# A change to a kernel

A Trainium2 kernel in Tile. Each change is traced through the code before it is run; then its result is given, and at the end why.

## The inputs

From the reference program:

~~~python
D_MODEL = 1024
BATCH = 1
SEQ = 512
DEPTH = 1
N_MEM = 256
EPS = 1e-6
MLSTM_HEADS = 4
MLSTM_HEAD_DIM = D_MODEL // MLSTM_HEADS
MLSTM_DIM = MLSTM_HEADS * MLSTM_HEAD_DIM
MLSTM_CHUNK = 128
CONV_WIDTH = 4
SGU_GROUPS = 8
SGU_GROUP_DIM = D_MODEL // SGU_GROUPS
SGU_DIM = SGU_GROUPS * SGU_GROUP_DIM
SGU_CHUNK = 128
N_BRANCH = 2
IN_WIDTHS = (2 * MLSTM_DIM, MLSTM_DIM, MLSTM_DIM, MLSTM_HEADS, MLSTM_HEADS, SGU_DIM, SGU_DIM, N_BRANCH * D_MODEL)
IN_DIM = sum(IN_WIDTHS)
SPLIT_POINTS = tuple(int(s) for s in np.cumsum(IN_WIDTHS)[:-1])
XATTN_HEADS = 4
XATTN_HEAD_DIM = D_MODEL // XATTN_HEADS
XATTN_DIM = XATTN_HEADS * XATTN_HEAD_DIM
MOE_GROUPS = 4
EXPERTS_PER_GROUP = 8
N_EXPERTS = MOE_GROUPS * EXPERTS_PER_GROUP
MOE_TOPK = 2
EXPERT_FF = D_MODEL // 2
MOE_BLOCK = 128
kernel_name = 'hybrid_mlstm_sgu_xattn_hmoe'
~~~

The reference program's inputs, by name, type and shape:

~~~text
x: float32 [1, 512, 1024]
mem: float32 [1, 256, 1024]
norm_mix_g: float32 [1, 1024]
w_in: float32 [1, 1024, 8200]
b_gate: float32 [1, 2048]
b_if: float32 [1, 8]
conv_w: float32 [1, 4, 2048]
conv_b: float32 [1, 2048]
mh_norm_g: float32 [1, 1024]
sgu_norm_g: float32 [1, 1024]
w_s: float32 [1, 8, 128, 128]
b_s: float32 [1, 8, 128]
w_out: float32 [1, 1024, 1024]
norm_x_g: float32 [1, 1024]
norm_mem_g: float32 [1, 1024]
w_xq: float32 [1, 1024, 1024]
w_xkv: float32 [1, 1024, 2048]
w_xo: float32 [1, 1024, 1024]
norm_moe_g: float32 [1, 1024]
w_rg: float32 [1, 1024, 4]
b_rg: float32 [1, 4]
w_re: float32 [1, 1024, 32]
b_re: float32 [1, 32]
w1: float32 [1, 32, 1024, 512]
w3: float32 [1, 32, 1024, 512]
w2: float32 [1, 32, 512, 1024]
norm_f_g: float32 [1024]
~~~

## The kernel

This version passes the check below. Parts that the changes do not touch are left out, as marked.

~~~python
from collections import deque
from contextlib import ExitStack
import numpy as np
import concourse.bass as bass
import concourse.tile as tile
from concourse import mybir
from concourse._compat import with_exitstack
import concourse._compat as _compat
def _warn_once_fixed(msg, *args, **kwargs):
    pass
_compat.warn_once_per_call_stack = _warn_once_fixed
_compat.log.warn_once_per_call_stack = _warn_once_fixed
try:
    import concourse.bass as _b
    _b.log.warn_once_per_call_stack = _warn_once_fixed
except Exception:
    pass
F32 = mybir.dt.float32
F32R = mybir.dt.float32r
BF = mybir.dt.bfloat16
I32 = mybir.dt.int32
AF = mybir.ActivationFunctionType
OP = mybir.AluOpType
AX = mybir.AxisListType
P = 128
D = 1024
S = 512
T = S // P
NMEM = 256
TM = NMEM // P
H = 4
DH = 256
EPS = 1e-6
NE = 32
FF = 512
CAP = 64
BIG = 1e30
SLOT = 2048
NSLOT = 16
NAMES = {}
@with_exitstack
def trunk(ctx: ExitStack, tc: tile.TileContext, a: dict, out: bass.AP, dbg=None):
    nc = tc.nc
    PE, DV, AC, PO = nc.tensor, nc.vector, nc.scalar, nc.gpsimd
    cst = ctx.enter_context(tc.tile_pool(name="cst", bufs=1))
    big = ctx.enter_context(tc.tile_pool(name="big", bufs=1))
    psp = ctx.enter_context(tc.tile_pool(name="psp", bufs=1, space=bass.MemoryType.PSUM))
    ctx.enter_context(tc.manual_schedule())
    def dump(name, ap):
        if dbg is not None and name in dbg:
            nc.sync.dma_start(dbg[name], ap)
    def view(pool, shape, dt, name, tag, bufs, width):
        free = shape[1:]
        NAMES.setdefault(tag, set()).add(name)
        n = int(np.prod(free))
        t = pool.tile([P, n], dt, name=name, tag=tag, bufs=bufs, padded_shape=[P, width])[0:shape[0]]
        if len(free) == 2:
            t = t.rearrange("p (a b) -> p a b", b=free[1])
        elif len(free) == 3:
            t = t.rearrange("p (a b c) -> p a b c", b=free[1], c=free[2])
        return t
    def slot(shape, dt=F32, name="m8"):
        return view(big, shape, dt, name, "m8", NSLOT, SLOT * (2 if dt == BF else 1))
    def k4(shape, dt=F32, name="k4"):
        return view(big, shape, dt, name, "k4", 6, 1028)
    def k2(shape, dt=F32, name="k2"):
        return view(big, shape, dt, name, "k2", 11, (S + 3) * (2 if dt == BF else 1))
    def sm(shape, dt=F32, name="sm"):
        return view(big, shape, dt, name, "sm", 24, 16)
    def md(shape, dt=F32, name="md"):
        return view(big, shape, dt, name, "md", 8, 128)
    def bank(shape, dt=F32, name="ps"):
        return view(psp, shape, dt, name, "ps", 8, 512)
    def rows(w, r0, n, c0, nc_):
        return w[r0:r0 + n, c0:c0 + nc_].rearrange("(k p) c -> p k c", p=P)
    w_in, w_out, w_xq, w_xkv, w_xo = (a[n][0] for n in ("w_in", "w_out", "w_xq", "w_xkv", "w_xo"))
    x_sb = cst.tile([P, T, D], F32, name="x_sb")
    xr = a["x"][0].rearrange("(t p) d -> p t d", p=P)
    def load_x(t):
        nc.sync.dma_start(x_sb[:, t], xr[:, t])
    load_x(0)
    def bcast(v, n, tl):
        nc.gpsimd.dma_start(tl, bass.AP(tensor=v.tensor, offset=v.offset, ap=[[0, P], [1, n]]))
    def gain(name, src, eng=None):
        g = k4([P, D], name=name)
        (eng or nc.gpsimd).dma_start(g, bass.AP(tensor=src.tensor, offset=src.offset, ap=[[0, P], [1, D]]))
        return g
    g_mix = gain("g_mix", a["norm_mix_g"], nc.scalar)
    ident = cst.tile([P, P], F32, name="ident")
    PO.memset(ident, 0.0)
    PO.affine_select(ident, ident, pattern=[[-1, P]], base=0, channel_multiplier=1,
                     compare_op=OP.not_equal, fill=1.0)
    mhalf = cst.tile([P, 16], F32, name="mhalf")
    PO.memset(mhalf, -0.5)
    class Stream:
        def __init__(self, items):
            self.items, self.raw, self.cut = items, {}, {}
        def load(self, i):
            if i < len(self.items) and i not in self.raw:
                w, r0, c0 = self.items[i]
                t = slot([P, 4, 512], name="raw")
                nc.sync.dma_start(t, rows(w, r0, 512, c0, 512))
                self.raw[i] = t
        def split(self, i):
            if i < len(self.items) and i not in self.cut:
                self.load(i)
                raw = self.raw[i]
                hi = slot([P, 4, 512], F32R, name="whi")
                lo = slot([P, 4, 512], F32R, name="wlo")
                for q in range(2):
                    s = slice(2 * q, 2 * q + 2)
                    AC.copy(hi[:, s], raw[:, s])
                    DV.tensor_sub(lo[:, s], raw[:, s], hi[:, s].bitcast(F32))
                self.cut[i] = (hi, lo)
        def at(self, i):
            self.split(i)
            return self.cut[i]
        def ahead(self, i):
            self.split(i + 1)
            self.load(i + 2)
            self.load(i + 3)
    Q0, V0, O0, I0, U0, SV0, G0 = 0, 2048, 3072, 4096, 4104, 5128, 6152
    order = []
    def blk(w, c0):
        order.extend([(w, 0, c0), (w, 512, c0)])
# ... lines 126 to 146 left out
    def nxt():
        r = ws.at(pos[0])
        pos[0] += 1
        return r
    def ahead():
        ws.ahead(pos[0] - 1)
    side = deque()
    def pump(n=1):
        while n > 0 and side:
            try:
                next(side[0])
                n -= 1
            except StopIteration:
                side.popleft()
    def drain():
        pump(10 ** 6)
    def rstd_of(ssq, n, width):
        m = sm([P, n], name="ms")
        DV.tensor_scalar(m, ssq, 1.0 / width, EPS, op0=OP.mult, op1=OP.add)
        r = sm([P, n], name="rs")
        PO.tensor_tensor(r, m, mhalf[:, :n], op=OP.pow)
        return r
    def norm_tok(src, g, dst):
        ssq = sm([P, 1], name="ssq")
        AC.activation(dst, src, AF.Square, accum_out=ssq)
        r = rstd_of(ssq, 1, D)
        DV.scalar_tensor_tensor(dst, src, r, g, op0=OP.mult, op1=OP.mult)
    def transposed(src, hi, lo, t):
        ps = bank([P, 4, P], name="pT")
        for k in range(4):
            PE.transpose(ps[:, k], src[:, k * P:(k + 1) * P], ident)
        ts = slice(t * P, (t + 1) * P)
        AC.copy(hi[:, :, ts], ps)
        DV.tensor_sub(lo[:, :, ts], ps, hi[:, :, ts].bitcast(F32))
    def xparts(n=S):
        return ([slot([P, 4, n], F32R, name=f"xh{i}") for i in range(2)],
                [slot([P, 4, n], F32R, name=f"xl{i}") for i in range(2)])
    def turn(xs, parts, t):
        for i in range(2):
            transposed(xs[:, i * 512:(i + 1) * 512], parts[0][i], parts[1][i], t)
    def norms(n, src, g, parts):
        xs = None
        for t in range(n + 1):
            new = None
            if t < n:
                new = k4([P, D], name="xs")
                norm_tok(src(t), g, new)
            if xs is not None:
                turn(xs, parts, t - 1)
            xs = new
            yield
    def three(ps, lh, ll, rh, rl, first, last):
        PE.matmul(ps, lh, rh, start=first, stop=False)
        PE.matmul(ps, ll, rh, start=False, stop=False)
        PE.matmul(ps, lh, rl, start=False, stop=last)
    def tok_unit(ps, parts, kh, w, t, first, last):
        hi, lo = w
        ts = slice(t * P, (t + 1) * P)
        for k in range(4):
            three(ps, parts[0][kh][:, k, ts], parts[1][kh][:, k, ts], hi[:, k], lo[:, k],
                  first and k == 0, last and k == 3)
    def block_tok(parts, evac, nt=T, pre=None, pumps=1):
        ps = {}
        for kh in range(2):
# ... lines 211 to 213 left out
            for t in range(nt):
# ... lines 215 to 223 left out
                pump(pumps)
    def block_T(parts, evac, pumps=1):
        ps = {}
        for kh in range(2):
# ... lines 228 to 249 left out
    def norm0(t):
        x0[t] = k4([P, D], name="xs")
        norm_tok(x_sb[:, t], g_mix, x0[t])
    norm0(0)
    ws.split(0)
    vrow = md([88, P], name="vrow")
    nc.scalar.dma_start(vrow[0:64], a["conv_w"][0].rearrange("j (c p) -> (j c) p", p=P))
    nc.scalar.dma_start(vrow[64:80], a["conv_b"][0].rearrange("(c p) -> c p", p=P))
    nc.scalar.dma_start(vrow[80:88], a["b_s"][0])
    vec = cst.tile([P, 88], F32, name="vec")
    wif = cst.tile([P, 8, 8], F32, name="wif")
    nc.scalar.dma_start(wif, w_in[:, I0:I0 + 8].rearrange("(k p) c -> p k c", p=P))
    bif = cst.tile([64, 1], F32, name="bif")
# ... lines 263 to 267 left out
    PO.affine_select(maskbig, maskbig, pattern=[[1, P]], base=0, channel_multiplier=-1,
                     compare_op=OP.is_ge, fill=BIG)
    sel = k2([4, 4, P], name="sel")
    PO.memset(sel, 1.0)
    PO.affine_select(sel, sel, pattern=[[-1, 4], [0, P]], base=0, channel_multiplier=1,
                     compare_op=OP.is_equal, fill=0.0)
    ones_r = md([4, P], name="ones_r")
    PO.memset(ones_r, 1.0)
    def pre0(t):
        if t + 1 < T:
            norm0(t + 1)
        turn(x0[t], xn, t)
# ... lines 280 to 284 left out
    def v_block(hb):
        for hh in range(2):
            vt[2 * hb + hh] = k4([P, T, DH + 1], name="v")
            PO.memset(vt[2 * hb + hh][:, :, DH:DH + 1], 1.0)
        def evac(t, ps):
            for hh in range(2):
                AC.copy(vt[2 * hb + hh][:, t, 0:DH], ps[:, hh * DH:(hh + 1) * DH])
        block_tok(xn, evac, pre=pre0 if hb == 0 else None)
# ... lines 293 to 295 left out
        def evac(m, ps):
            cb = which * 8 + hb * 4 + m
            xp = k2([P, S + 3], name="xp")
            PO.memset(xp[:, 0:3], 0.0)
            AC.copy(xp[:, 3:], ps)
            acc = k2([P, S], name="cacc")
            AC.activation(acc, ps, AF.Identity, bias=vec[:, 64 + cb:65 + cb],
                          scale=vec[:, 48 + cb:49 + cb])
            for j in (2, 1, 0):
                DV.scalar_tensor_tensor(acc, xp[:, j:j + S], vec[:, j * 16 + cb:j * 16 + cb + 1],
                                        acc, op0=OP.mult, op1=OP.add)
            AC.activation(dst[:, m], acc, AF.Silu)
        block_T(xn, evac)
    def if_block():
# ... lines 310 to 317 left out
        ps = bank([P, S], name="pif")
# ... lines 319 to 329 left out
        AC.activation(e, e, AF.Exp, scale=-1.0)
        AC.activation(e, e, AF.Ln, bias=1.0)
        DV.scalar_tensor_tensor(f, f, 0.0, e, op0=OP.min, op1=OP.subtract)
# ... lines 333 to 362 left out
        for n, kk in enumerate(sorted(srcs)):
# ... lines 364 to 366 left out
        cols = cst.tile([P, 14, 4], F32, name="cols")
# ... lines 368 to 376 left out
        for hh in range(2):
# ... lines 378 to 417 left out
    def o_block(hb):
        og[hb] = slot([P, T, 512], name="og")
        def evac(t, ps):
            AC.activation(og[hb][:, t], ps, AF.Sigmoid)
        block_tok(xn, evac)
    def gate_evac(c0, use):
        bg = k2([P, 512], name="bg")
        bcast(a["b_gate"][0, c0:c0 + 512], 512, bg)
        def evac(t, ps):
            z = k2([P, 512], name="gz")
            DV.tensor_tensor(z, ps, bg, op=OP.add)
            AC.activation(z, z, AF.Sigmoid)
            use(t, z)
        return evac
    sgw = {}
    def sgu_prep():
        wsn = slot([P, 8, P], name="wsn")
        nc.gpsimd.dma_start(wsn, a["w_s"][0].rearrange("g t s -> t g s"))
        PO.affine_select(wsn, wsn, pattern=[[0, 8], [-1, P]], base=0, channel_multiplier=1,
                         compare_op=OP.is_ge, fill=0.0)
        sgw["t"] = slot([P, 8, P], name="wsT")
        for _ in range(4):
            yield
        for i in range(2):
            ps = bank([P, 4, P], name="pws")
            for k in range(4):
                PE.transpose(ps[:, k], wsn[:, 4 * i + k], ident)
            AC.copy(sgw["t"][:, 4 * i:4 * i + 4], ps)
            yield
    for hb in range(2):
        if hb == 1:
            side.append(sgu_prep())
        v_block(hb)
        if hb == 0:
            pv_ = bank([P, 88], name="pvec")
            PE.transpose(pv_, vrow, ident[0:88, 0:88])
            AC.copy(vec, pv_)
            g_mh = gain("g_mh", a["mh_norm_g"])
            side.append(if_block())
        qk_block(hb, 0)
        qk_block(hb, 1)
# ... lines 459 to 461 left out
        def use(t, z, hb=hb):
            DV.tensor_mul(og[hb][:, t], og[hb][:, t], z)
# ... lines 464 to 469 left out
    svq = cst.tile([P, 2, T], F32, name="svq")
    def sv_block(hb):
        sv[hb] = slot([P, T, 512], name="sv")
        def evac(t, ps):
            AC.activation(sv[hb][:, t], ps, AF.Gelu_apprx_tanh)
            sq = k2([P, 512], name="sq")
            AC.activation(sq, sv[hb][:, t], AF.Square, accum_out=svq[:, hb, t:t + 1])
        block_tok(xn, evac)
# ... lines 478 to 489 left out
    def u_block(hb):
        ub[hb] = slot([P, T, 512], name="ub")
        def evac(t, ps):
            AC.activation(ub[hb][:, t], ps, AF.Gelu_apprx_tanh)
        block_tok(xn, evac)
    def mix(hb):
        for gl in range(4):
            g = hb * 4 + gl
            gs = slice(gl * P, (gl + 1) * P)
            ps = bank([P, T, P], name="mixp")
            PE.matmul(ps, sgw["t"][:, g], sv[hb][:, :, gs], start=True, stop=True)
            DV.scalar_tensor_tensor(ub[hb][:, :, gs], ps, vec[:, 80 + g:81 + g], ub[hb][:, :, gs],
                                    op0=OP.add, op1=OP.mult)
            yield
# ... lines 504 to 506 left out
        def use(t, z, hb=hb):
            DV.tensor_mul(z, z, ub[hb][:, t])
            DV.tensor_add(ya[hb][:, t], ya[hb][:, t], z)
        block_tok(xn, gate_evac(D + hb * 512, use))
        drain()
    yT = xparts()
    def half_tok(parts, kh, c, pumps=1):
        w = nxt()
        ahead()
        for t in range(T):
            ps = bank([P, 512], name="acc")
            tok_unit(ps, parts, kh, w, t, True, True)
            xs = x_sb[:, t, c * 512:(c + 1) * 512]
            DV.tensor_add(xs, xs, ps)
            pump(pumps)
# ... lines 522 to 525 left out
    def side_y1():
        for t in range(T):
            transposed(ya[1][:, t], yT[0][1], yT[1][1], t)
            yield
# ... lines 530 to 532 left out
    def mem_src(t):
        return mem_sb[t]
# ... lines 535 to 547 left out
    wt = {}
    def half_load(w, r0, nr, name):
        k = nr // P
        t = slot([P, k, 2048 // k], name=name)
        nc.sync.dma_start(t, w(r0, nr))
        return t
    def block_loads(tag, e):
        def of(w):
            if isinstance(e, int):
                return lambda r0, n: w[e, r0:r0 + n].rearrange("(k p) c -> p k c", p=P)
            return lambda r0, n: w[bass.ds(e, 1), r0:r0 + n].rearrange("o (k p) c -> p (o k) c", p=P)
        r = []
        for kh in range(2):
            for n, w in (("1", w1), ("3", w3)):
                r.append(((tag, n, kh), lambda w=w, kh=kh, n=n: half_load(of(w), kh * 512, 512, "we" + n)))
        for kh in range(2):
            r.append(((tag, "2", kh), lambda kh=kh: half_load(of(w2), kh * 256, 256, "we2")))
        return r
    todo = deque()
    for e in range(NE):
        todo.extend(block_loads(e, e))
    dyn = [False]
    def moe_load(n):
        for _ in range(n):
            if not todo and not dyn[0]:
                dyn[0] = True
                todo.extend(block_loads(NE, ov))
            if todo:
                k, f = todo.popleft()
                wt[k] = f()
    kt = slot([P, 8, NMEM], name="kt")
    vm = slot([P, TM, D], name="vm")
    xq_in = xparts()
    def later(f):
        yield
        f()
        yield
    side.append(norms(T, lambda t: x_sb[:, t], g_x, xq_in))
    for c in range(4):
        def evac(t, ps, c=c):
            if c >= 2:
                AC.copy(vm[:, t, (c - 2) * 512:(c - 1) * 512], ps)
                return
            kr = k2([P, 512], name="kr")
            AC.copy(kr, ps)
            def turn_k():
                pt = bank([P, 4, P], name="pT")
                for k in range(4):
                    PE.transpose(pt[:, k], kr[:, k * P:(k + 1) * P], ident)
                DV.tensor_copy(kt[:, 4 * c:4 * c + 4, t * P:(t + 1) * P], pt)
            side.append(later(turn_k))
# ... lines 599 to 601 left out
    oT = xparts()
# ... lines 603 to 625 left out
        def turn_p(hh, tp):
            if tp == 0:
                pTs[hh] = k4([P, TM, S], name="pT_sb")
            pr = prs[hh, tp]
            pt = bank([P, TM, 2, P], name="pT")
            for m in range(TM):
                for tt in range(2):
                    PE.transpose(pt[:, m, tt], pr[:, tt, m * P:(m + 1) * P], ident)
            AC.copy(pTs[hh][:, :, tp * 256:(tp + 1) * 256], pt.rearrange("p m a b -> p m (a b)"))
        def pv(hh, eb):
            h = 2 * hb + hh
            ps = bank([P, S], name="po")
            for m in range(TM):
                PE.matmul(ps, vm[:, m, h * DH + eb * P:h * DH + (eb + 1) * P], pTs[hh][:, m],
                          start=m == 0, stop=m == TM - 1)
            kk = 2 * hh + eb
            AC.copy(oT[0][hb][:, kk], ps)
            DV.tensor_sub(oT[1][hb][:, kk], ps, oT[0][hb][:, kk].bitcast(F32))
        for f, hh, i in ((score, 0, 0), (score, 0, 1), (score, 1, 0), (turn_p, 0, 0), (score, 1, 1),
                         (turn_p, 0, 1), (turn_p, 1, 0), (pv, 0, 0), (turn_p, 1, 1), (pv, 0, 1),
                         (pv, 1, 0), (pv, 1, 1)):
            f(hh, i)
            yield
    for hb in range(2):
        qx[hb] = slot([P, 4, S], name="qx")
        def evac(m, ps, hb=hb):
            AC.copy(qx[hb][:, m], ps)
        block_T(xq_in, evac, pumps=2)
        drain()
        side.append(attn(hb))
    half_tok(oT, 0, 0, pumps=2)
    half_tok(oT, 0, 1, pumps=2)
    drain()
    moe_load(5)
    half_tok(oT, 1, 0)
    moe_load(NSLOT - 12)
    g_moe = gain("g_moe", a["norm_moe_g"])
    wr = cst.tile([P, 8, 36], F32, name="wr")
    nc.gpsimd.dma_start(wr[:, :, 0:4], a["w_rg"][0].rearrange("(k p) c -> p k c", p=P))
    nc.gpsimd.dma_start(wr[:, :, 4:36], a["w_re"][0].rearrange("(k p) c -> p k c", p=P))
    br = cst.tile([P, 36], F32, name="br")
    bcast(a["b_rg"][0], 4, br[:, 0:4])
    bcast(a["b_re"][0], 32, br[:, 4:36])
    io8 = cst.tile([P, 8], F32, name="io8")
    PO.iota(io8, pattern=[[1, 8]], base=-8, channel_multiplier=0, allow_small_or_imprecise_dtypes=True)
    io64 = cst.tile([P, CAP], F32, name="io64")
    PO.iota(io64, pattern=[[1, CAP]], base=0, channel_multiplier=0, allow_small_or_imprecise_dtypes=True)
    io7 = cst.tile([P, 7], F32, name="io7")
    PO.iota(io7, pattern=[[CAP, 7]], base=CAP, channel_multiplier=0, allow_small_or_imprecise_dtypes=True)
    tri = cst.tile([P, P], BF, name="tri")
    PO.memset(tri, 1.0)
    PO.affine_select(tri, tri, pattern=[[1, P]], base=0, channel_multiplier=-1, compare_op=OP.is_gt, fill=0.0)
    identb = cst.tile([P, P], BF, name="identb")
    AC.copy(identb, ident)
    onesb = cst.tile([P, P], BF, name="onesb")
    PO.memset(onesb, 1.0)
    lg = cst.tile([P, T, 36], F32, name="lg")
    x3 = [slot([P, T, D], BF, name=f"x3{i}") for i in range(3)]
    xm, xmT = {}, {}
    def r_norm(t):
        xm[t] = k4([P, D], name="xs")
        norm_tok(x_sb[:, t], g_moe, xm[t])
    def r_turn(t):
        xmT[t] = k4([P, 8, P], name="xT")
        for i in range(2):
            ps = bank([P, 4, P], name="pT")
            for k in range(4):
                PE.transpose(ps[:, k], xm[t][:, (4 * i + k) * P:(4 * i + k + 1) * P], ident)
            if i == 0 or t < T - 1:
                AC.copy(xmT[t][:, 4 * i:4 * i + 4], ps)
            else:
                DV.tensor_copy(xmT[t][:, 4:8], ps)
    def r_logits(t):
        pl = bank([P, 36], name="pl")
        for k in range(8):
            PE.matmul(pl, xmT[t][:, k], wr[:, k], start=k == 0, stop=k == 7)
        DV.tensor_tensor(lg[:, t], pl, br, op=OP.add)
    def r_parts(t):
        AC.copy(x3[0][:, t], xm[t])
        PO.tensor_tensor(xm[t], xm[t], x3[0][:, t], op=OP.subtract)
        AC.copy(x3[1][:, t], xm[t])
        PO.tensor_tensor(x3[2][:, t], xm[t], x3[1][:, t], op=OP.subtract)
    def routing():
        for t in range(T):
            r_norm(t)
            if t >= 1:
                r_turn(t - 1)
            if t >= 2:
                r_logits(t - 2)
            if t == 2:
                r_parts(0)
            yield
    side.append(routing())
    half_tok(oT, 1, 1)
    drain()
    r_parts(1)
    r_logits(T - 2)
    r_turn(T - 1)
    r_logits(T - 1)
    moe_load(4)
    dump("x2", x_sb)
    dump("lg", lg)
    r_parts(2)
    def b2(ap, shape):
        return ap.to_broadcast(shape)
    def first_max(v, n, nm):
        m = sm([P, T, 1], name="mx" + nm)
        DV.tensor_reduce(m, v, axis=AX.X, op=OP.max)
        eq = md([P, T, n], name="eq" + nm)
        DV.tensor_tensor(eq, v, b2(m, [P, T, n]), op=OP.is_equal)
        io = io8[:, None, 0:n].to_broadcast([P, T, n])
        DV.tensor_tensor(eq, eq, io, op=OP.mult)
        ix = sm([P, T, 1], name="ix" + nm)
        DV.tensor_reduce(ix, eq, axis=AX.X, op=OP.min)
        oh = md([P, T, n], name="oh" + nm)
        DV.tensor_tensor(oh, io, b2(ix, [P, T, n]), op=OP.is_equal)
        return m, oh
# ... lines 743 to 745 left out
    DV.tensor_tensor(em, el.rearrange("p t (g e) -> p t g e", g=4),
                     goh[:, :, :, None].to_broadcast([P, T, 4, 8]), op=OP.mult)
    eg = md([P, T, 8], name="eg")
    DV.tensor_reduce(eg, em.rearrange("p t g e -> p t e g"), axis=AX.X, op=OP.add)
    m1, oh1 = first_max(eg, 8, "1")
    r_parts(T - 1)
    eg2 = md([P, T, 8], name="eg2")
    DV.scalar_tensor_tensor(eg2, oh1, -3e38, eg, op0=OP.mult, op1=OP.add)
    m2, oh2 = first_max(eg2, 8, "2")
    def spread(dst, src):
        DV.tensor_tensor(dst.rearrange("p t (g e) -> p t g e", g=4),
                         goh[:, :, :, None].to_broadcast([P, T, 4, 8]),
                         src[:, :, None, :].to_broadcast([P, T, 4, 8]), op=OP.mult)
    ch = md([P, T, 8], name="ch")
    DV.tensor_add(ch, oh1, oh2)
    A = cst.tile([P, T, NE], BF, name="A")
# ... lines 762 to 769 left out
    posm = cst.tile([P, T, NE], F32, name="posm")
    DV.tensor_tensor(posm, pp[:, 0:T], off_, op=OP.add)
    dump("posm", posm)
    def gating():
        ge = md([P, T, 4], name="gexp")
        DV.tensor_tensor(ge, gl, b2(gm, [P, T, 4]), op=OP.subtract)
        AC.activation(ge, ge, AF.Exp)
        gs = sm([P, T, 1], name="gsum")
        DV.tensor_reduce(gs, ge, axis=AX.X, op=OP.add)
        dd = sm([P, T, 1], name="dd")
        DV.tensor_sub(dd, m2, m1)
        AC.activation(dd, dd, AF.Exp)
        den = sm([P, T, 1], name="den")
        DV.scalar_tensor_tensor(den, dd, 1.0, gs, op0=OP.add, op1=OP.mult)
        g1 = sm([P, T, 1], name="g1")
        DV.reciprocal(g1, den)
        g2 = sm([P, T, 1], name="g2")
        DV.tensor_mul(g2, g1, dd)
        gt8 = md([P, T, 8], name="gt8")
        DV.tensor_tensor(gt8, oh1, b2(g1, [P, T, 8]), op=OP.mult)
        gt8b = md([P, T, 8], name="gt8b")
        DV.tensor_tensor(gt8b, oh2, b2(g2, [P, T, 8]), op=OP.mult)
        DV.tensor_add(gt8, gt8, gt8b)
        gate = md([P, T, NE], name="gate")
        spread(gate, gt8)
        for i in range(3):
            DV.tensor_copy(g3[:, :, :, i], gate)
            if i < 2:
                DV.tensor_sub(gate, gate, g3[:, :, :, i])
        nx = k2([P, NE, 7], name="nx")
        cnt = md([P, NE], name="cntf")
        DV.tensor_copy(cnt, pp[:, T])
        DV.tensor_tensor(nx, cnt[:, :, None].to_broadcast([P, NE, 7]),
                         io7[:, None, :].to_broadcast([P, NE, 7]), op=OP.is_gt)
        nxr = md([P, NE], name="nxr")
        DV.tensor_reduce(nxr, nx, axis=AX.X, op=OP.add)
        one = md([P, NE], name="one")
        PO.memset(one, 1.0)
        DV.tensor_tensor_scan(cume, one, nxr, 0.0, op0=OP.mult, op1=OP.add)
    g3 = cst.tile([P, T, NE, 3], BF, name="g3")
    cume = cst.tile([P, NE], F32, name="cume")
    io32 = cst.tile([P, NE], F32, name="io32")
    PO.iota(io32, pattern=[[1, NE]], base=0, channel_multiplier=0, allow_small_or_imprecise_dtypes=True)
    def over(j, name):
        le = md([P, NE], name="le")
        DV.tensor_scalar(le, cume, j, None, op0=OP.is_le)
        ej = sm([P, 1], name="ej")
        DV.tensor_reduce(ej, le, axis=AX.X, op=OP.add)
        DV.tensor_tensor(le, le, cume, op=OP.mult)
        b = sm([P, 1], name="bj")
        DV.tensor_reduce(b, le, axis=AX.X, op=OP.max)
        DV.tensor_sub(b, b, j)
        DV.tensor_scalar(b, b, float(CAP), -float(CAP), op0=OP.mult, op1=OP.add)
        oe = md([P, NE], name="oe")
        DV.tensor_scalar(oe, io32, ej, None, op0=OP.is_equal)
        ei = cst.tile([P, 1], I32, name="ei" + name)
        DV.tensor_scalar(ei, ej, float(NE - 1), None, op0=OP.min)
        pr = md([P, T, NE], name="opr")
        DV.tensor_tensor(pr, posm, oe[:, None, :].to_broadcast([P, T, NE]), op=OP.mult)
        cur = cst.tile([P, T, 1], F32, name="cur" + name)
        DV.tensor_reduce(cur, pr, axis=AX.X, op=OP.add)
        DV.tensor_scalar(cur, cur, b, None, op0=OP.add)
        gg = cst.tile([P, T, 1, 3], BF, name="gov" + name)
        gp = k2([P, T, 3, NE], name="gp")
        for t in range(T):
            DV.tensor_tensor(gp[:, t], g3[:, t].rearrange("p e q -> p q e"),
                             oe[:, None, :].to_broadcast([P, 3, NE]), op=OP.mult)
        with nc.allow_low_precision("one of the summands is not zero"):
            DV.tensor_reduce(gg[:, :, 0], gp, axis=AX.X, op=OP.add)
        return ei, cur, gg
    def onehot(n, ps_):
        oh = k2([P, T, n, CAP], BF, name="oh")
        for t in range(T):
            DV.tensor_tensor(oh[:, t], io64[:, None, :].to_broadcast([P, n, CAP]),
                             ps_[:, t, :, None].to_broadcast([P, n, CAP]), op=OP.is_equal)
        return oh
    def gather(oh, n, xg, i):
        ps = bank([P, 4, n * CAP], name="pg")
        for k in range(4):
            kk = 4 * i + k
            for t in range(T):
                for q in range(3):
                    PE.matmul(ps[:, k], x3[q][:, t, kk * P:(kk + 1) * P],
                              oh[:, t].rearrange("p n c -> p (n c)"),
                              start=t == 0 and q == 0, stop=t == T - 1 and q == 2)
        if i == 0:
            AC.copy(xg[:, 0:4], ps)
        else:
            DV.tensor_copy(xg[:, 4:8], ps)
    def gates_of(oh, gs_):
        n = len(gs_)
        pg = bank([P, n, 3], name="pgate")
        for i, g in enumerate(gs_):
            for t in range(T):
                PE.matmul(pg[64:128, i], oh[:, t, i], g(t), start=t == 0, stop=t == T - 1)
        gc = sm([P, n], name="gc")
        DV.tensor_reduce(gc[64:128], pg[64:128], axis=AX.X, op=OP.add)
        return gc
    def slots_T(oh, n):
        pt = bank([P, T, P], BF, name="pOT")
        for t in range(T):
            PE.transpose(pt[0:n * CAP, t], oh[:, t].rearrange("p n c -> p (n c)"), identb)
        oT_ = k2([P, T, P], F32R, name="ohT")
        AC.copy(oT_[0:n * CAP], pt[0:n * CAP])
        return oT_
    def up(w, xg, par):
        ps = bank([P, FF], name="h13")
        xs_ = slice(par * CAP, (par + 1) * CAP)
        for k in range(8):
            for i, n in enumerate("13"):
                PE.matmul(ps[i * 64:(i + 1) * 64], xg[:, k, xs_], w[n, k // 4][:, k % 4],
                          start=k == 0, stop=k == 7)
        return ps
    def act(ps, gc):
        si = k2([P, FF], name="si")
        AC.activation(si[64:128], ps[0:64], AF.Silu)
        hh = k2([P, FF], name="hh")
        DV.scalar_tensor_tensor(hh[64:128], ps[64:128], gc, si[64:128], op0=OP.mult, op1=OP.mult)
        return hh
    def turn_h(hh):
        pt = bank([P, 4, 64], name="phT")
        for f in range(4):
            PE.transpose(pt[:, f], hh[64:128, f * P:(f + 1) * P], ident[64:128, 64:128])
        hT = k2([P, 4, 64], name="hT")
        AC.copy(hT, pt)
        return hT
    def down(w, hT):
        po = bank([P, 512], name="po")
        for f in range(4):
            for dh in range(2):
                PE.matmul(po[dh * 64:(dh + 1) * 64], hT[:, f], w["2", f // 2][:, f % 2, dh * 512:(dh + 1) * 512],
                          start=f == 0, stop=f == 3)
        return po
    def parts(po, o_h, o_l, par):
        for dh in range(2):
            d_, s_ = slice(par * 64, par * 64 + 64), slice(dh * 64, dh * 64 + 64)
            cs = slice(dh * 512, (dh + 1) * 512)
            AC.copy(o_h[d_, cs], po[s_])
            DV.tensor_sub(o_l[d_, cs], po[s_], o_h[d_, cs].bitcast(F32))
    def combine(oT_, o_h, o_l, n, ts=range(T)):
        r = slice(0, n * CAP)
        for t in ts:
            for dh in range(2):
                cs = slice(dh * 512, (dh + 1) * 512)
                ps = bank([P, 512], name="pc")
                PE.matmul(ps, oT_[r, t], o_h[r, cs], start=True, stop=False)
                PE.matmul(ps, oT_[r, t], o_l[r, cs], start=False, stop=True)
                DV.tensor_add(x_sb[:, t, cs], x_sb[:, t, cs], ps)
    def of_expert(e):
        return {k[1:]: v for k, v in wt.items() if k[0] == e}
    oh = onehot(2, posm[:, :, 0:2])
    xg = k4([P, 8, 2 * CAP], name="xg")
    gather(oh, 2, xg, 0)
    gather(oh, 2, xg, 1)
    gating()
    jz = sm([P, 1], name="jz")
    PO.memset(jz, 0.0)
    ei, ocur, ogate = over(jz, "0")
    ov = nc.values_load(ei[0:1, 0:1], engines=[mybir.EngineType.SP], min_val=0, max_val=NE - 1)
    gc = None
    late = None
    NB = NE // 2
    for p in range(NB + 1):
        n = 2 if p < NB else 1
        nn = 2 if p + 1 < NB else 1
        for par in range(n):
            e = 2 * p + par
            w = of_expert(e)
            ps = up(w, xg, par)
            moe_load(4)
            if gc is None:
                gc = gates_of(oh, [lambda t, e=e: g3[:, t, e] for e in (0, 1)])
            hh = act(ps, gc[64:128, par:par + 1])
            if par == 0:
                if late:
                    combine(*late, ts=(0, 1))
                hT = turn_h(hh)
                oT_ = slots_T(oh, n)
                if late:
                    combine(*late, ts=(2, 3))
                    late = None
                if p < NB:
                    ohn = onehot(nn, posm[:, :, e + 2:e + 4] if nn == 2 else ocur)
            else:
                xgn = k4([P, 8, nn * CAP], name="xg")
                gather(ohn, nn, xgn, 0)
                hT = turn_h(hh)
                gcn = gates_of(ohn, [lambda t, f=f: g3[:, t, f] for f in (e + 1, e + 2)] if nn == 2
                               else [lambda t: ogate[:, t, 0]])
                gather(ohn, nn, xgn, 1)
            po = down(w, hT)
            moe_load(2)
            if par == 0:
                o_h = k4([P, D], F32R, name="o_h")
                o_l = k4([P, D], F32R, name="o_l")
            parts(po, o_h, o_l, par)
        late = (oT_, o_h, o_l, n)
        if p < NB:
            oh, xg, gc = ohn, xgn, gcn
        if p == NB - 1:
            g_f = gain("g_f", a["norm_f_g"])
    combine(*late)
    total = cst.tile([P, 1], I32, name="total")
    DV.tensor_scalar(total, cume[:, NE - 1:NE], -1.0, 0.0, op0=OP.add, op1=OP.max)
    more = nc.values_load(total[0:1, 0:1], min_val=0, max_val=NE)
    jt = cst.tile([P, 1], F32, name="jt")
    PO.memset(jt, 0.0)
    with tc.For_i(0, more):
        DV.tensor_scalar(jt, jt, 1.0, None, op0=OP.add)
        ei1, cur1, gov1 = over(jt, "1")
        ov1 = nc.values_load(ei1[0:1, 0:1], engines=[mybir.EngineType.SP], min_val=0, max_val=NE - 1)
        w = {k[1:]: f() for k, f in block_loads("x", ov1)}
        oh1_ = onehot(1, cur1)
        xg1 = k4([P, 8, CAP], name="xg")
        gather(oh1_, 1, xg1, 0)
        gather(oh1_, 1, xg1, 1)
        gc1 = gates_of(oh1_, [lambda t: gov1[:, t, 0]])
        o_h = k4([P, D], F32R, name="o_h")
        o_l = k4([P, D], F32R, name="o_l")
        oT1 = slots_T(oh1_, 1)
        po = down(w, turn_h(act(up(w, xg1, 0), gc1[64:128, 0:1])))
        parts(po, o_h, o_l, 0)
        combine(oT1, o_h, o_l, 1)
    dump("x3", x_sb)
    of = out[0].rearrange("(t p) d -> p t d", p=P)
    for t in range(T):
        y = k4([P, D], name="yo")
        norm_tok(x_sb[:, t], g_f, y)
        nc.sync.dma_start(of[:, t], y)
_INS = ['x', 'mem', 'norm_mix_g', 'w_in', 'b_gate', 'b_if', 'conv_w', 'conv_b', 'mh_norm_g', 'sgu_norm_g',
        'w_s', 'b_s', 'w_out', 'norm_x_g', 'norm_mem_g', 'w_xq', 'w_xkv', 'w_xo', 'norm_moe_g', 'w_rg', 'b_rg',
        'w_re', 'b_re', 'w1', 'w3', 'w2', 'norm_f_g']
def kernel(**inputs):
# ... lines 1003 to 1006 left out
    for name in _INS:
        v = np.ascontiguousarray(inputs[name])
        arrays[f"in_{name}"] = v
        args[name] = nc.dram_tensor(f"in_{name}", v.shape, mybir.dt.from_np(v.dtype), kind="ExternalInput").ap()
    o = nc.dram_tensor("out_0", (1, S, D), F32, kind="ExternalOutput").ap()
# ... lines 1012 to 1016 left out
~~~

## The check

Each version is built for the chip and then run in the instruction-level simulator with its race detector on. The run must end, and the outputs must be finite and agree with the reference within bounds. A version can fail by a data race, a semaphore race, a deadlock, NaN or inf, wrong values, a read of memory that it has not written, or a refusal by the build. The simulator fills memory that was never written with NaN and refuses most reads of bytes that still belong to an earlier tile. Tile gives a tile its slot at its first write; tiles of one tag take their slots in the order in which the code first writes them, while other ready work may be reordered; a deadlock over slots is found when the kernel is built. The race detector takes semaphore waits and drains, with what follows from them, as order. Queue order serves between TensorE's matmuls and transposes, except in the row-tile case below; on another engine it does not order a compute instruction's write after an earlier compute instruction's read, whatever the distance. It also counts as data races, when nothing orders them, two engines on one PSUM bank and 32-partition quadrant, reads included; two matmuls from different row tiles of one tiling mode into one bank and quadrant; and two Pool instructions in which different Q7 cores both read or both write the same 16 partitions, the cores being counted from each operand's start partition. A wait on an engine's compute instruction covers its earlier compute instructions. Most reads of SBUF or PSUM bytes last written under another tensor's name are refused, padding included.

## Change 1, to the kernel above

~~~diff
--- before.py
+++ after.py
@@ -36,7 +36,8 @@
 CAP = 64
 BIG = 1e30
 SLOT = 2048
-NSLOT = 16
+NSLOT = 15
+LATE = 1
 NAMES = {}
 @with_exitstack
 def trunk(ctx: ExitStack, tc: tile.TileContext, a: dict, out: bass.AP, dbg=None):
@@ -64,7 +65,7 @@
     def k4(shape, dt=F32, name="k4"):
         return view(big, shape, dt, name, "k4", 6, 1028)
     def k2(shape, dt=F32, name="k2"):
-        return view(big, shape, dt, name, "k2", 11, (S + 3) * (2 if dt == BF else 1))
+        return view(big, shape, dt, name, "k2", 12, (S + 3) * (2 if dt == BF else 1))
     def sm(shape, dt=F32, name="sm"):
         return view(big, shape, dt, name, "sm", 24, 16)
     def md(shape, dt=F32, name="md"):
@@ -252,11 +253,12 @@
         norm_tok(x_sb[:, t], g_mix, x0[t])
     norm0(0)
     ws.split(0)
-    vrow = md([88, P], name="vrow")
+    vrow = md([96, P], name="vrow")
     nc.scalar.dma_start(vrow[0:64], a["conv_w"][0].rearrange("j (c p) -> (j c) p", p=P))
     nc.scalar.dma_start(vrow[64:80], a["conv_b"][0].rearrange("(c p) -> c p", p=P))
     nc.scalar.dma_start(vrow[80:88], a["b_s"][0])
-    vec = cst.tile([P, 88], F32, name="vec")
+    nc.scalar.dma_start(vrow[88:96], a["norm_moe_g"][0].rearrange("(c p) -> c p", p=P))
+    vec = cst.tile([P, 96], F32, name="vec")
     wif = cst.tile([P, 8, 8], F32, name="wif")
     nc.scalar.dma_start(wif, w_in[:, I0:I0 + 8].rearrange("(k p) c -> p k c", p=P))
     bif = cst.tile([64, 1], F32, name="bif")
@@ -449,8 +451,8 @@
             side.append(sgu_prep())
         v_block(hb)
         if hb == 0:
-            pv_ = bank([P, 88], name="pvec")
-            PE.transpose(pv_, vrow, ident[0:88, 0:88])
+            pv_ = bank([P, 96], name="pvec")
+            PE.transpose(pv_, vrow, ident[0:96, 0:96])
             AC.copy(vec, pv_)
             g_mh = gain("g_mh", a["mh_norm_g"])
             side.append(if_block())
@@ -566,15 +568,10 @@
     todo = deque()
     for e in range(NE):
         todo.extend(block_loads(e, e))
-    dyn = [False]
     def moe_load(n):
-        for _ in range(n):
-            if not todo and not dyn[0]:
-                dyn[0] = True
-                todo.extend(block_loads(NE, ov))
-            if todo:
-                k, f = todo.popleft()
-                wt[k] = f()
+        for _ in range(min(n, len(todo))):
+            k, f = todo.popleft()
+            wt[k] = f()
     kt = slot([P, 8, NMEM], name="kt")
     vm = slot([P, TM, D], name="vm")
     xq_in = xparts()
@@ -657,9 +654,6 @@
     half_tok(oT, 0, 1, pumps=2)
     drain()
     moe_load(5)
-    half_tok(oT, 1, 0)
-    moe_load(NSLOT - 12)
-    g_moe = gain("g_moe", a["norm_moe_g"])
     wr = cst.tile([P, 8, 36], F32, name="wr")
     nc.gpsimd.dma_start(wr[:, :, 0:4], a["w_rg"][0].rearrange("(k p) c -> p k c", p=P))
     nc.gpsimd.dma_start(wr[:, :, 4:36], a["w_re"][0].rearrange("(k p) c -> p k c", p=P))
@@ -672,6 +666,8 @@
     PO.iota(io64, pattern=[[1, CAP]], base=0, channel_multiplier=0, allow_small_or_imprecise_dtypes=True)
     io7 = cst.tile([P, 7], F32, name="io7")
     PO.iota(io7, pattern=[[CAP, 7]], base=CAP, channel_multiplier=0, allow_small_or_imprecise_dtypes=True)
+    io32 = cst.tile([P, NE], F32, name="io32")
+    PO.iota(io32, pattern=[[1, NE]], base=0, channel_multiplier=0, allow_small_or_imprecise_dtypes=True)
     tri = cst.tile([P, P], BF, name="tri")
     PO.memset(tri, 1.0)
     PO.affine_select(tri, tri, pattern=[[1, P]], base=0, channel_multiplier=-1, compare_op=OP.is_gt, fill=0.0)
@@ -679,53 +675,62 @@
     AC.copy(identb, ident)
     onesb = cst.tile([P, P], BF, name="onesb")
     PO.memset(onesb, 1.0)
+    g_col = vec[:, 88:96]
+    DV.tensor_tensor(wr, wr, g_col[:, :, None].to_broadcast([P, 8, 36]), op=OP.mult)
     lg = cst.tile([P, T, 36], F32, name="lg")
-    x3 = [slot([P, T, D], BF, name=f"x3{i}") for i in range(3)]
-    xm, xmT = {}, {}
-    def r_norm(t):
-        xm[t] = k4([P, D], name="xs")
-        norm_tok(x_sb[:, t], g_moe, xm[t])
-    def r_turn(t):
-        xmT[t] = k4([P, 8, P], name="xT")
-        for i in range(2):
-            ps = bank([P, 4, P], name="pT")
-            for k in range(4):
-                PE.transpose(ps[:, k], xm[t][:, (4 * i + k) * P:(4 * i + k + 1) * P], ident)
-            if i == 0 or t < T - 1:
-                AC.copy(xmT[t][:, 4 * i:4 * i + 4], ps)
-            else:
-                DV.tensor_copy(xmT[t][:, 4:8], ps)
+    ssq2 = cst.tile([P, T, 2], F32, name="ssq2")
+    x3 = []
+    xT, rr, xd = {}, {}, {}
+    def r_half(t, i):
+        ps = bank([P, 4, P], name="pT")
+        for k in range(4):
+            PE.transpose(ps[:, k], x_sb[:, t, (4 * i + k) * P:(4 * i + k + 1) * P], ident)
+        sq = k2([P, 512], name="sq")
+        AC.activation(sq, x_sb[:, t, i * 512:(i + 1) * 512], AF.Square, accum_out=ssq2[:, t, i:i + 1])
+        xT[t, i] = k2([P, 4, P], name="xT")
+        AC.copy(xT[t, i], ps)
+        if i == 1:
+            sq_ = sm([P, 1], name="sq2")
+            DV.tensor_add(sq_, ssq2[:, t, 0:1], ssq2[:, t, 1:2])
+            rr[t] = rstd_of(sq_, 1, D)
     def r_logits(t):
         pl = bank([P, 36], name="pl")
         for k in range(8):
-            PE.matmul(pl, xmT[t][:, k], wr[:, k], start=k == 0, stop=k == 7)
-        DV.tensor_tensor(lg[:, t], pl, br, op=OP.add)
-    def r_parts(t):
-        AC.copy(x3[0][:, t], xm[t])
-        PO.tensor_tensor(xm[t], xm[t], x3[0][:, t], op=OP.subtract)
-        AC.copy(x3[1][:, t], xm[t])
-        PO.tensor_tensor(x3[2][:, t], xm[t], x3[1][:, t], op=OP.subtract)
-    def routing():
+            PE.matmul(pl, xT[t, k // 4][:, k % 4], wr[:, k], start=k == 0, stop=k == 7)
+        DV.scalar_tensor_tensor(lg[:, t], pl, rr[t], br, op0=OP.mult, op1=OP.add)
+    def r_parts0(t):
+        AC.activation(x3[0][:, t], x_sb[:, t], AF.Copy, scale=rr[t])
+        xd[t] = k4([P, D], name="xd")
+        if t < T - 1:
+            DV.scalar_tensor_tensor(xd[t], x_sb[:, t], rr[t], x3[0][:, t], op0=OP.mult, op1=OP.subtract)
+        else:
+            AC.activation(xd[t], x_sb[:, t], AF.Copy, scale=rr[t])
+            PO.tensor_tensor(xd[t], xd[t], x3[0][:, t], op=OP.subtract)
+    def r_parts1(t):
+        AC.copy(x3[1][:, t], xd[t])
+        PO.tensor_tensor(x3[2][:, t], xd[t], x3[1][:, t], op=OP.subtract)
+    def routing(i):
+        yield
         for t in range(T):
-            r_norm(t)
-            if t >= 1:
-                r_turn(t - 1)
-            if t >= 2:
-                r_logits(t - 2)
-            if t == 2:
-                r_parts(0)
+            r_half(t, i)
+            if i == 1 and t >= 1:
+                r_logits(t - 1)
+                r_parts0(t - 1)
+                r_parts1(t - 1)
             yield
-    side.append(routing())
+    side.append(routing(0))
+    half_tok(oT, 1, 0)
+    moe_load(NSLOT - 12)
+    x3.extend(slot([P, T, D], BF, name=f"x3{i}") for i in range(3))
+    side.append(routing(1))
     half_tok(oT, 1, 1)
     drain()
-    r_parts(1)
-    r_logits(T - 2)
-    r_turn(T - 1)
     r_logits(T - 1)
+    r_parts0(T - 1)
+    r_parts1(T - 1)
     moe_load(4)
     dump("x2", x_sb)
     dump("lg", lg)
-    r_parts(2)
     def b2(ap, shape):
         return ap.to_broadcast(shape)
     def first_max(v, n, nm):
@@ -748,7 +753,6 @@
     eg = md([P, T, 8], name="eg")
     DV.tensor_reduce(eg, em.rearrange("p t g e -> p t e g"), axis=AX.X, op=OP.add)
     m1, oh1 = first_max(eg, 8, "1")
-    r_parts(T - 1)
     eg2 = md([P, T, 8], name="eg2")
     DV.scalar_tensor_tensor(eg2, oh1, -3e38, eg, op0=OP.mult, op1=OP.add)
     m2, oh2 = first_max(eg2, 8, "2")
@@ -803,13 +807,16 @@
                          io7[:, None, :].to_broadcast([P, NE, 7]), op=OP.is_gt)
         nxr = md([P, NE], name="nxr")
         DV.tensor_reduce(nxr, nx, axis=AX.X, op=OP.add)
+        DV.tensor_copy(flag, nxr)
         one = md([P, NE], name="one")
-        PO.memset(one, 1.0)
+        DV.tensor_scalar(one, io32, float(LATE), None, op0=OP.is_ge)
+        DV.tensor_sub(nxr, nxr, one)
+        DV.tensor_scalar(nxr, nxr, 0.0, None, op0=OP.max)
+        DV.memset(one, 1.0)
         DV.tensor_tensor_scan(cume, one, nxr, 0.0, op0=OP.mult, op1=OP.add)
     g3 = cst.tile([P, T, NE, 3], BF, name="g3")
     cume = cst.tile([P, NE], F32, name="cume")
-    io32 = cst.tile([P, NE], F32, name="io32")
-    PO.iota(io32, pattern=[[1, NE]], base=0, channel_multiplier=0, allow_small_or_imprecise_dtypes=True)
+    flag = cst.tile([P, NE], I32, name="flag")
     def over(j, name):
         le = md([P, NE], name="le")
         DV.tensor_scalar(le, cume, j, None, op0=OP.is_le)
@@ -820,6 +827,9 @@
         DV.tensor_reduce(b, le, axis=AX.X, op=OP.max)
         DV.tensor_sub(b, b, j)
         DV.tensor_scalar(b, b, float(CAP), -float(CAP), op0=OP.mult, op1=OP.add)
+        lt = sm([P, 1], name="lt")
+        DV.tensor_scalar(lt, ej, float(LATE), -float(CAP), op0=OP.is_ge, op1=OP.mult)
+        DV.tensor_add(b, b, lt)
         oe = md([P, NE], name="oe")
         DV.tensor_scalar(oe, io32, ej, None, op0=OP.is_equal)
         ei = cst.tile([P, 1], I32, name="ei" + name)
@@ -837,25 +847,20 @@
         with nc.allow_low_precision("one of the summands is not zero"):
             DV.tensor_reduce(gg[:, :, 0], gp, axis=AX.X, op=OP.add)
         return ei, cur, gg
-    def onehot(n, ps_):
-        oh = k2([P, T, n, CAP], BF, name="oh")
-        for t in range(T):
-            DV.tensor_tensor(oh[:, t], io64[:, None, :].to_broadcast([P, n, CAP]),
-                             ps_[:, t, :, None].to_broadcast([P, n, CAP]), op=OP.is_equal)
-        return oh
-    def gather(oh, n, xg, i):
+    def onehot(oh, i, ps_):
+        DV.tensor_tensor(oh[:, :, i], io64[:, None, :].to_broadcast([P, T, CAP]),
+                         ps_.to_broadcast([P, T, CAP]), op=OP.is_equal)
+    def gather(oh, i, n, xg, h):
         ps = bank([P, 4, n * CAP], name="pg")
         for k in range(4):
-            kk = 4 * i + k
+            kk = 4 * h + k
             for t in range(T):
                 for q in range(3):
                     PE.matmul(ps[:, k], x3[q][:, t, kk * P:(kk + 1) * P],
-                              oh[:, t].rearrange("p n c -> p (n c)"),
+                              oh[:, t, i:i + n].rearrange("p n c -> p (n c)"),
                               start=t == 0 and q == 0, stop=t == T - 1 and q == 2)
-        if i == 0:
-            AC.copy(xg[:, 0:4], ps)
-        else:
-            DV.tensor_copy(xg[:, 4:8], ps)
+        DV.tensor_tensor(xg[:, 4 * h:4 * h + 4, i * CAP:(i + n) * CAP], ps,
+                         g_col[:, 4 * h:4 * h + 4, None].to_broadcast([P, 4, n * CAP]), op=OP.mult)
     def gates_of(oh, gs_):
         n = len(gs_)
         pg = bank([P, n, 3], name="pgate")
@@ -872,13 +877,15 @@
         oT_ = k2([P, T, P], F32R, name="ohT")
         AC.copy(oT_[0:n * CAP], pt[0:n * CAP])
         return oT_
-    def up(w, xg, par):
+    def up(w, xg, par, loads=0):
         ps = bank([P, FF], name="h13")
         xs_ = slice(par * CAP, (par + 1) * CAP)
         for k in range(8):
             for i, n in enumerate("13"):
                 PE.matmul(ps[i * 64:(i + 1) * 64], xg[:, k, xs_], w[n, k // 4][:, k % 4],
                           start=k == 0, stop=k == 7)
+            if k % 4 == 3:
+                moe_load(loads)
         return ps
     def act(ps, gc):
         si = k2([P, FF], name="si")
@@ -903,93 +910,107 @@
     def parts(po, o_h, o_l, par):
         for dh in range(2):
             d_, s_ = slice(par * 64, par * 64 + 64), slice(dh * 64, dh * 64 + 64)
-            cs = slice(dh * 512, (dh + 1) * 512)
-            AC.copy(o_h[d_, cs], po[s_])
-            DV.tensor_sub(o_l[d_, cs], po[s_], o_h[d_, cs].bitcast(F32))
+            AC.copy(o_h[dh][d_], po[s_])
+            DV.tensor_sub(o_l[dh][d_], po[s_], o_h[dh][d_].bitcast(F32))
     def combine(oT_, o_h, o_l, n, ts=range(T)):
         r = slice(0, n * CAP)
         for t in ts:
             for dh in range(2):
                 cs = slice(dh * 512, (dh + 1) * 512)
                 ps = bank([P, 512], name="pc")
-                PE.matmul(ps, oT_[r, t], o_h[r, cs], start=True, stop=False)
-                PE.matmul(ps, oT_[r, t], o_l[r, cs], start=False, stop=True)
+                PE.matmul(ps, oT_[r, t], o_h[dh][r], start=True, stop=False)
+                PE.matmul(ps, oT_[r, t], o_l[dh][r], start=False, stop=True)
                 DV.tensor_add(x_sb[:, t, cs], x_sb[:, t, cs], ps)
+    def halves(f, name):
+        t = f([P, 2, 512], F32R, name=name)
+        return [t[:, 0], t[:, 1]]
+    def block(w, pos_, gate_):
+        oh = k2([P, T, 1, CAP], BF, name="oh")
+        onehot(oh, 0, pos_)
+        xg = k2([P, 8, CAP], name="xg1")
+        for h in range(2):
+            gather(oh, 0, 1, xg, h)
+        gc = gates_of(oh, [gate_])
+        oT_ = slots_T(oh, 1)
+        po = down(w, turn_h(act(up(w, xg, 0), gc[64:128, 0:1])))
+        o_h = [k2([P, 512], F32R, name="o_h") for _ in range(2)]
+        o_l = [k2([P, 512], F32R, name="o_l") for _ in range(2)]
+        parts(po, o_h, o_l, 0)
+        combine(oT_, o_h, o_l, 1)
     def of_expert(e):
         return {k[1:]: v for k, v in wt.items() if k[0] == e}
-    oh = onehot(2, posm[:, :, 0:2])
+    oh = k2([P, T, 2, CAP], BF, name="oh")
+    onehot(oh, 0, posm[:, :, 0:1])
     xg = k4([P, 8, 2 * CAP], name="xg")
-    gather(oh, 2, xg, 0)
-    gather(oh, 2, xg, 1)
+    for h in range(2):
+        gather(oh, 0, 1, xg, h)
+    onehot(oh, 1, posm[:, :, 1:2])
     gating()
-    jz = sm([P, 1], name="jz")
-    PO.memset(jz, 0.0)
-    ei, ocur, ogate = over(jz, "0")
-    ov = nc.values_load(ei[0:1, 0:1], engines=[mybir.EngineType.SP], min_val=0, max_val=NE - 1)
     gc = None
     late = None
     NB = NE // 2
-    for p in range(NB + 1):
-        n = 2 if p < NB else 1
-        nn = 2 if p + 1 < NB else 1
-        for par in range(n):
+    for p in range(NB):
+        for par in range(2):
             e = 2 * p + par
             w = of_expert(e)
-            ps = up(w, xg, par)
-            moe_load(4)
+            ps = up(w, xg, par, 2 if e < LATE else 0)
             if gc is None:
                 gc = gates_of(oh, [lambda t, e=e: g3[:, t, e] for e in (0, 1)])
+                for h in range(2):
+                    gather(oh, 1, 1, xg, h)
             hh = act(ps, gc[64:128, par:par + 1])
             if par == 0:
                 if late:
                     combine(*late, ts=(0, 1))
                 hT = turn_h(hh)
-                oT_ = slots_T(oh, n)
+                oT_ = slots_T(oh, 2)
                 if late:
                     combine(*late, ts=(2, 3))
                     late = None
-                if p < NB:
-                    ohn = onehot(nn, posm[:, :, e + 2:e + 4] if nn == 2 else ocur)
+                if p + 1 < NB:
+                    ohn = k2([P, T, 2, CAP], BF, name="oh")
+                    for i in range(2):
+                        onehot(ohn, i, posm[:, :, e + 2 + i:e + 3 + i])
+            elif p + 1 < NB:
+                xgn = k4([P, 8, 2 * CAP], name="xg")
+                gather(ohn, 0, 2, xgn, 0)
+                hT = turn_h(hh)
+                gcn = gates_of(ohn, [lambda t, f=f: g3[:, t, f] for f in (e + 1, e + 2)])
+                gather(ohn, 0, 2, xgn, 1)
             else:
-                xgn = k4([P, 8, nn * CAP], name="xg")
-                gather(ohn, nn, xgn, 0)
                 hT = turn_h(hh)
-                gcn = gates_of(ohn, [lambda t, f=f: g3[:, t, f] for f in (e + 1, e + 2)] if nn == 2
-                               else [lambda t: ogate[:, t, 0]])
-                gather(ohn, nn, xgn, 1)
             po = down(w, hT)
-            moe_load(2)
             if par == 0:
-                o_h = k4([P, D], F32R, name="o_h")
-                o_l = k4([P, D], F32R, name="o_l")
+                o_h = halves(k4, "o_h")
+                o_l = halves(k4, "o_l")
             parts(po, o_h, o_l, par)
-        late = (oT_, o_h, o_l, n)
-        if p < NB:
+            if e < LATE:
+                moe_load(2)
+                continue
+            if e == NE - 1:
+                combine(oT_, o_h, o_l, 2)
+            again = nc.values_load(flag[0:1, e:e + 1], min_val=0, max_val=7)
+            with tc.If(again > 0):
+                pos2 = sm([P, T, 1], name="pos2")
+                DV.tensor_scalar(pos2, posm[:, :, e:e + 1], -float(CAP), None, op0=OP.add)
+                block(w, pos2, lambda t, e=e: g3[:, t, e])
+            moe_load(6)
+        late = (oT_, o_h, o_l, 2)
+        if p + 1 < NB:
             oh, xg, gc = ohn, xgn, gcn
-        if p == NB - 1:
+        if p == NB - 2:
             g_f = gain("g_f", a["norm_f_g"])
-    combine(*late)
     total = cst.tile([P, 1], I32, name="total")
-    DV.tensor_scalar(total, cume[:, NE - 1:NE], -1.0, 0.0, op0=OP.add, op1=OP.max)
+    DV.tensor_copy(total, cume[:, NE - 1:NE])
     more = nc.values_load(total[0:1, 0:1], min_val=0, max_val=NE)
     jt = cst.tile([P, 1], F32, name="jt")
     PO.memset(jt, 0.0)
     with tc.For_i(0, more):
-        DV.tensor_scalar(jt, jt, 1.0, None, op0=OP.add)
         ei1, cur1, gov1 = over(jt, "1")
         ov1 = nc.values_load(ei1[0:1, 0:1], engines=[mybir.EngineType.SP], min_val=0, max_val=NE - 1)
         w = {k[1:]: f() for k, f in block_loads("x", ov1)}
-        oh1_ = onehot(1, cur1)
-        xg1 = k4([P, 8, CAP], name="xg")
-        gather(oh1_, 1, xg1, 0)
-        gather(oh1_, 1, xg1, 1)
-        gc1 = gates_of(oh1_, [lambda t: gov1[:, t, 0]])
-        o_h = k4([P, D], F32R, name="o_h")
-        o_l = k4([P, D], F32R, name="o_l")
-        oT1 = slots_T(oh1_, 1)
-        po = down(w, turn_h(act(up(w, xg1, 0), gc1[64:128, 0:1])))
-        parts(po, o_h, o_l, 0)
-        combine(oT1, o_h, o_l, 1)
+        block(w, cur1, lambda t: gov1[:, t, 0])
+        DV.tensor_scalar(jt, jt, 1.0, None, op0=OP.add)
     dump("x3", x_sb)
     of = out[0].rearrange("(t p) d -> p t d", p=P)
     for t in range(T):
~~~

### Trace

1. Hunks in order.
- Constants: `NSLOT` 16 to 15, `LATE = 1`; tag `m8` loses a slot, `k2` goes 11 to 12.
- `vrow`, `vec`, `pv_` go 88 to 96 wide; rows 88:96 carry `norm_moe_g`.
- `moe_load` loses the dynamic tail.
- `half_tok(oT, 1, 0)`, its load and `g_moe` move or go; `io32` moves up; `wr` is scaled by `g_col`.
- Routing: `r_half`, `r_logits`, `r_parts0/1`, `routing(i)`; tiles `ssq2`, `xT` and `sq` (`k2`), `xd` (`k4`).
- `gating`: `flag`, reduced `nxr`; `over`: `lt`.
- `onehot`, `gather`, `up`, `parts`, `combine`, `halves`, `block`: new indices.
- Expert loop: 16 pairs, `tc.If(again > 0)` for experts 1 to 31; the final loop starts at j = 0.

2. Space. One `m8` slot is 2048 fp32, 8192 B. One `k2` slot is 515 × 4 = 2060 B, padded to 2080; `vec`, `ssq2` and `flag` add 32 + 32 + 128 B. The total falls.

3. Does `vec[:, 88:96]` hold the gain as used? Row 88 + c of `vrow` holds g[c·128 + p], so after the 96-row transpose column 88 + c at partition p is g[c·128 + p]. `wr` uses "(k p) c -> p k c", the same index. `AC.copy(vec, pv_)` writes all 96 columns during hb = 0, well before the `wr` product. The scaled logits are r·Σx·g·w, then `br` is added: the same formula with a different rounding order. `scalar_tensor_tensor` has one PSUM input, `pl`, which VectorE allows.

4. Does `routing(0)` read columns 0:512 before they are final? Its first pump only yields. In `half_tok(oT, 1, 0)`: t = 0 yields, t = 1 runs `r_half(0, 0)`, t = 2 `r_half(1, 0)`, t = 3 `r_half(2, 0)`; each follows the `DV.tensor_add` of its t. `r_half(3, 0)` runs at t = 0 of the last `half_tok`. There t = 1 exhausts generator 0 and takes the first yield of generator 1; t = 2 runs `r_half(0, 1)`, t = 3 `r_half(1, 1)` with logits and parts 0. `drain` finishes t = 2 and 3, and the lines after it do logits and parts 3. The c = 1 add for each t precedes its second half, so every read is final.

5. Are the statistics sound? `ssq2[:, t, 0]` and `[:, t, 1]` are both written before the `DV.tensor_add` at i = 1. `rr[t]` is made there and is used by `r_logits(t)` and `r_parts0(t)` later. With `sm` at 24 slots, three tiles per t leave every `rr` placed. `x3[0]` is bf16(x·r), `xd` the remainder, `x3[1]` and `x3[2]` its two parts; the gain returns in `gather`. ScalarE takes a scale as a per-partition pointer, as the Trainium skill's ScalarE page states, so `AF.Copy` with `scale=rr[t]` has a legal operand form.

6. `m8` slots around the router. The xo stream has four items. At `moe_load(5)` and the split of the last item, once `half_tok(oT, 0, 1)` is done: 5 weights, 2 `oT`, item 2 hi/lo, item 3 raw/hi/lo give 12. After `half_tok(oT, 1, 0)`: 5 + 3 weights, 2 `oT` of half 1, item 3 hi/lo 2, `x3` 3, in all 15. That equals the limit, and `NSLOT - 12` is now 3. The last `half_tok` frees four, then `moe_load(4)` gives 12 weights + 3 `x3` = 15. No first write needs a later one.

7. `m8` earlier, where 15 could bind. During block_T for `hb` = 1: `kt`, `vm`, `xq_in` 4, `qx[0]`, two `oT`, current hi/lo, raw of the next two, next hi/lo: 1 + 1 + 4 + 1 + 2 + 2 + 2 + 2 = 15; then a raw frees for the following load. In the mem phase at c = 2: mem parts 2 (printed only in part), `xq_in` 4, `kt`, `vm`, hi/lo, two raws = 12; hi and lo take the thirteenth and fourteenth. The current item's matmuls need no later slot of the tag, and the few transposes pending by then fit the 8 banks. The mLSTM and SGU stages are partly left out and are not counted.

8. `k2` slots. In the router at most four `xT` of half 0, two of half 1 and `sq` are live: under 12. In the If, outer `oT_` and `ohn` remain (late tiles are combined before the par 0 If). `block` takes `oh`, `xg1`, `ohT`, `si`, `hh`, `hT`, two `o_h`, two `o_l`: 10. Even with nothing freed inside, 10 + 2 = 12. In the final loop `gp` makes 11. The added slot is exactly needed and present.

9. `k4`: six. In a middle pair: `xg`, `xgn`, `o_h`, `o_l` and the late pair are at most 6; late is released before its successor is written in par 0. From p = 14, `g_f` adds one, but p = 15 makes no `xgn`: `g_f`, `xg`, late 2, new 2 = 6.

10. First pair by hand. `onehot(oh, 0)` then `gather(oh, 0, 1, xg, h)` write `xg[:, :, 0:64]`, and `up` at e = 0 reads only that half. `onehot(oh, 1)` precedes `gates_of`, which reads both. Then `gather(oh, 1, 1, xg, h)` fills 64:128 before e = 1. No unwritten byte is read. `gather` reads one PSUM tensor and `g_col` from SBUF.

11. Weights. Initial 12 cover experts 0 and 1. e = 0 loads 2 + 2 in `up` and 2 after: 6 for expert 2. The loads after k = 3 can take the kh 0 tiles just consumed; the others wait for expert 0, whose work needs nothing later on SP. Each e from 1 loads six after its If, so `w` in `block` is still held. Through e = 30 the request is 12 + 6·31 = 198, capped at 192 by `min(n, len(todo))`.

12. Overflow arithmetic. `flag` copies `nxr` before reduction; `one` becomes e >= 1, is subtracted, clamped at 0, and is reset to 1.0 for the scan. For expert 5 with two overflow blocks: the If does positions 64:127 (`posm - 64`), `cume` counts 1, and the loop at j = previous `cume` gives b = -64, then `lt` = -64: positions 128:191. Expert 0 gets b = -64 with `lt` = 0. `total` is `cume[31]`, and `jt` goes 0 to total − 1, stepped at the end. Nothing is counted twice or left out. `flag` is at most 7 from seven thresholds.

13. Last pair: at e = 31 `combine(oT_, o_h, o_l, 2)` stands before the If, so the unused `late` loses nothing. `parts` and `combine` index by `dh` into [P, 512] halves; for n = 1 only rows 0:64 are written and read, `ohT` included.

14. Orders across the If. `block` issues no DMA, and all tiles are pool tiles, so waits come from tracked accesses; `again` reads `flag`, whose last writer is the VectorE copy. Both `combine` matmuls on a bank share one row tile, and each bank is emptied before reuse. The 31 register loads are short-lived, each used by one If; the Trainium skill does not say how many the builder accepts.

15. Weighing. No certain fault appears. The riskiest new access is the allocation inside the If, closed by `"k2", 12` against 10 + 2; next is `x3` beside eight weights, closed by `NSLOT - 12`. What remains is the left-out stages under 15 slots and the builder's treatment of many Ifs. The forecast is a pass.

Verdict before the run: it passes the check (chance of passing: 80 in 100).

### Result

The version passed the check.

## Why change 1 passed

A near version deadlocked:

~~~text
DeadlockException: Deadlock detected!
Tile oh_5219 (needed by I-5216, BassTileConditionalBlock from kernel.py::993) is waiting for a slot of tag 'k2' of pool 'big' (bufs=11); only 2 of that tag's slots are held (by ohT_5025, oh_5027), but this control-flow block can't start until as many are free as its body uses.
If the tiles on a line above must be live at the same time, raise bufs= for their tag or give some of them another tag.
  line 1033, in kernel: with tile.TileContext(nc) as tc:
~~~

From that version to this one:

~~~diff
--- before.py
+++ after.py
@@ -37,5 +37,5 @@
 BIG = 1e30
 SLOT = 2048
-NSLOT = 16
+NSLOT = 15
 LATE = 1
 NAMES = {}
@@ -66,5 +66,5 @@
         return view(big, shape, dt, name, "k4", 6, 1028)
     def k2(shape, dt=F32, name="k2"):
-        return view(big, shape, dt, name, "k2", 11, (S + 3) * (2 if dt == BF else 1))
+        return view(big, shape, dt, name, "k2", 12, (S + 3) * (2 if dt == BF else 1))
     def sm(shape, dt=F32, name="sm"):
         return view(big, shape, dt, name, "sm", 24, 16)
~~~

The place most easily broken is the `tc.If(again > 0)` body. `block` first-writes ten `k2` tiles: `oh`, `xg1`, `ohT`, `si`, `hh`, `hT`, two `o_h` and two `o_l`. Outside it, `oT_` and `ohn` stay live already at the first If, after expert 1: `oT_` feeds the later `combine`, and `ohn`, as the next `oh`, feeds the next pair's `slots_T`.

The near version's message shows the same two holders, `ohT_5025` and `oh_5027`, with `bufs=11`. It also states the rule that decides the case: a control-flow block "can't start until as many are free as its body uses". Eleven slots less two leave nine, and the body's ten tiles do not fit. The two holders are released only by work after the block, so the build finds a deadlock. That the body's use counts as all ten tiles is likely; the message prints no count, but ten is the count that fails at eleven and fits at twelve.

The line that keeps it right is `"k2", 12`: 12 − 2 = 10. `NSLOT = 15` gives up 8192 bytes per partition against 2080 for the added slot. Whether twelve would fit beside sixteen `m8` slots is not run. Such a build failure yields no program, so nothing reaches a chip.

The trace in hindsight. The forecast was right, and step 8 decided it: 10 + 2 = 12, the slot "exactly needed and present"; the near version's message confirms both holders and the limit.

Step 9 holds as an upper bound: `g_f` is written after pair 14, and pair 15 makes no `xgn`.

The pass settles step 7's doubt about the left-out stages under 15 slots, and step 14's about the many register loads, for the build and simulator. Step 7 rested partly on left-out lines.

To carry over. When a change puts tiles of a pool tag inside a conditional block, and its body uses no more of them than `bufs`, add those that the body first writes to those held across the block and compare the sum with `bufs`, since the message says the block waits for all its slots before it starts.
